# Moving the staging copies of the down-projection weights from the up phase into the second input projection, with a small helper for the last instruction of an engine

A Trainium2 kernel in Tile, reviewed for correctness before it was run.

## The reference

~~~python
import jax, jax.numpy as jnp
from jax import lax
import numpy as np
D_MODEL = 1024
BATCH = 1
SEQ = 2048
DEPTH = 1
HEAD_DIM = D_MODEL // 16
ATTN_HEADS = 6
ATTN_WIDTH = ATTN_HEADS * HEAD_DIM
ATTN_PATTERNS = ((128, 1), (512, 4), (2048, 16))
HEADS_PER_PATTERN = ATTN_HEADS // len(ATTN_PATTERNS)
CONV_GROUPS = 4
CONV_WIDTH = CONV_GROUPS * HEAD_DIM
CONV_TAPS = 31
LRU_HEADS = 6
LRU_WIDTH = LRU_HEADS * HEAD_DIM
LRU_CONV_TAPS = 4
LRU_C = 8.0
MIX_WIDTH = ATTN_WIDTH + CONV_WIDTH + LRU_WIDTH
D_FF = 4 * D_MODEL
RMS_EPS = 1e-6
LN_EPS = 1e-5
Q0 = 0
K0 = Q0 + ATTN_WIDTH
V0 = K0 + ATTN_WIDTH
CA0 = V0 + ATTN_WIDTH
CG0 = CA0 + CONV_WIDTH
LG0 = CG0 + CONV_WIDTH
LX0 = LG0 + LRU_WIDTH
IN_COLS = LX0 + LRU_WIDTH
kernel_name = "hymba_style_conv_dilattn_rglru_block"
def rmsnorm(x, g):
    xf = x.astype(jnp.float32)
    y = xf * lax.rsqrt(jnp.mean(xf * xf, axis=-1, keepdims=True) + RMS_EPS)
    return y.astype(x.dtype) * g
def layernorm(x, g, b):
    xf = x.astype(jnp.float32)
    mu = jnp.mean(xf, axis=-1, keepdims=True)
    var = jnp.mean(jnp.square(xf - mu), axis=-1, keepdims=True)
    y = (xf - mu) * lax.rsqrt(var + LN_EPS)
    return y.astype(x.dtype) * g + b
def alibi_slopes(n):
    return jnp.asarray(2.0 ** (-8.0 * np.arange(1, n + 1) / n), dtype=jnp.float32)
def causal_depthwise_conv(x, w, b):
    K, C = w.shape
    y = lax.conv_general_dilated(x, w[:, None, :], window_strides=(1,), padding=[(K - 1, 0)],
                                 dimension_numbers=("NWC", "WIO", "NWC"), feature_group_count=C)
    return y + b
def dilated_window_attention(q, k, v, slopes, window, dilation):
    B, S, H, Dh = q.shape
    W = window // dilation
    L = S // dilation
    nb = -(-L // W)
    Lp = nb * W
    def to_blocks(t):
        t = t.reshape(B, L, dilation, H, Dh).transpose(0, 2, 3, 1, 4)
        t = jnp.pad(t, ((0, 0), (0, 0), (0, 0), (0, Lp - L), (0, 0)))
        return t.reshape(B, dilation, H, nb, W, Dh)
    def with_prev(t):
        prev = jnp.pad(t, ((0, 0), (0, 0), (0, 0), (1, 0), (0, 0), (0, 0)))[:, :, :, :-1]
        return jnp.concatenate([prev, t], axis=4)
    qb = to_blocks(q)
    kb = with_prev(to_blocks(k))
    vb = with_prev(to_blocks(v))
    s = jnp.einsum("brhnqc,brhnkc->brhnqk", qb, kb).astype(jnp.float32) * (Dh ** -0.5)
    qi = jnp.arange(W)[:, None]
    kj = jnp.arange(2 * W)[None, :]
    dist = qi + W - kj
    band = (dist >= 0) & (dist <= W)
    has_prev = (jnp.arange(nb)[:, None, None] > 0) | (kj[None] >= W)
    valid = band[None] & has_prev
    bias = -slopes[:, None, None] * (dilation * dist).astype(jnp.float32)[None]
    s = jnp.where(valid[None, None, None], s + bias[None, None, :, None], -jnp.inf)
    m = jnp.max(s, axis=-1, keepdims=True)
    p = jnp.exp(s - m)
    l = jnp.sum(p, axis=-1, keepdims=True)
    o = jnp.einsum("brhnqk,brhnkc->brhnqc", p, vb.astype(jnp.float32)) / l
    lse = (m + jnp.log(l))[..., 0]
    o = o.reshape(B, dilation, H, Lp, Dh)[:, :, :, :L].transpose(0, 3, 1, 2, 4).reshape(B, S, H, Dh)
    lse = lse.reshape(B, dilation, H, Lp)[..., :L].transpose(0, 3, 1, 2).reshape(B, S, H)
    return o, lse
def attention_mixer(q, k, v):
    B, S = q.shape[:2]
    slopes = alibi_slopes(ATTN_HEADS)
    outs, lses = [], []
    for g, (window, dilation) in enumerate(ATTN_PATTERNS):
        sl = slice(g * HEADS_PER_PATTERN, (g + 1) * HEADS_PER_PATTERN)
        o, lse = dilated_window_attention(q[:, :, sl], k[:, :, sl], v[:, :, sl], slopes[sl], window, dilation)
        outs.append(o)
        lses.append(lse)
    o = jnp.stack(outs, axis=2)
    lse = jnp.stack(lses, axis=2)
    alpha = jax.nn.softmax(lse, axis=2)
    return (o * alpha[..., None]).reshape(B, S, ATTN_WIDTH).astype(q.dtype)
def conv_module(a, gate, dw_w, dw_b, ln_g, ln_b):
    u = a * jax.nn.sigmoid(gate)
    u = causal_depthwise_conv(u, dw_w, dw_b)
    u = layernorm(u, ln_g, ln_b)
    return jax.nn.silu(u)
def rg_lru(x, w_a, b_a, w_x, b_x, lam):
    B, S, C = x.shape
    xh = x.reshape(B, S, LRU_HEADS, C // LRU_HEADS)
    r = jax.nn.sigmoid(jnp.einsum("bshi,hio->bsho", xh, w_a).reshape(B, S, C) + b_a)
    i = jax.nn.sigmoid(jnp.einsum("bshi,hio->bsho", xh, w_x).reshape(B, S, C) + b_x)
    log_a = -LRU_C * r.astype(jnp.float32) * jax.nn.softplus(-lam.astype(jnp.float32))
    a = jnp.exp(log_a)
    b = jnp.sqrt(-jnp.expm1(2.0 * log_a)) * (i * x).astype(jnp.float32)
    def combine(left, right):
        a1, b1 = left
        a2, b2 = right
        return a1 * a2, a2 * b1 + b2
    _, h = lax.associative_scan(combine, (a, b), axis=1)
    return h.astype(x.dtype)
def recurrent_mixer(gate, xr, cw, cb, w_a, b_a, w_x, b_x, lam):
    u = causal_depthwise_conv(xr, cw, cb)
    return jax.nn.gelu(gate) * rg_lru(u, w_a, b_a, w_x, b_x, lam)
def hybrid_layer(x, norm1_g, w_in, conv_dw_w, conv_dw_b, conv_ln_g, conv_ln_b,
                 lru_conv_w, lru_conv_b, lru_wa, lru_ba, lru_wx, lru_bx, lru_lambda,
                 w_out, norm2_g, w_up, w_down):
    B, S, _ = x.shape
    h = rmsnorm(x, norm1_g)
    z = jnp.einsum("bsd,dc->bsc", h, w_in)
    q = z[..., Q0:K0].reshape(B, S, ATTN_HEADS, HEAD_DIM)
    k = z[..., K0:V0].reshape(B, S, ATTN_HEADS, HEAD_DIM)
    v = z[..., V0:CA0].reshape(B, S, ATTN_HEADS, HEAD_DIM)
    y_attn = attention_mixer(q, k, v)
    y_conv = conv_module(z[..., CA0:CG0], z[..., CG0:LG0], conv_dw_w, conv_dw_b, conv_ln_g, conv_ln_b)
    y_lru = recurrent_mixer(z[..., LG0:LX0], z[..., LX0:IN_COLS], lru_conv_w, lru_conv_b,
                            lru_wa, lru_ba, lru_wx, lru_bx, lru_lambda)
    mix = jnp.concatenate([y_attn, y_conv, y_lru], axis=-1)
    x = x + jnp.einsum("bsc,cd->bsd", mix, w_out)
    h2 = rmsnorm(x, norm2_g)
    ff = jnp.square(jax.nn.relu(jnp.einsum("bsd,df->bsf", h2, w_up)))
    return x + jnp.einsum("bsf,fd->bsd", ff, w_down)
def setup_inputs(seed: int = 0) -> dict:
    key = jax.random.key(seed)
    ks = jax.random.split(key, 20)
    n = jax.random.normal
    f32 = jnp.float32
    x = n(ks[0], (BATCH, SEQ, D_MODEL), f32)
    norm1_g = 1.0 + 0.02 * n(ks[1], (DEPTH, D_MODEL), f32)
    w_in = n(ks[2], (DEPTH, D_MODEL, IN_COLS), f32) * D_MODEL ** -0.5
    conv_dw_w = n(ks[3], (DEPTH, CONV_TAPS, CONV_WIDTH), f32) * CONV_TAPS ** -0.5
    conv_dw_b = 0.02 * n(ks[4], (DEPTH, CONV_WIDTH), f32)
    conv_ln_g = 1.0 + 0.02 * n(ks[5], (DEPTH, CONV_WIDTH), f32)
    conv_ln_b = 0.02 * n(ks[6], (DEPTH, CONV_WIDTH), f32)
    lru_conv_w = n(ks[7], (DEPTH, LRU_CONV_TAPS, LRU_WIDTH), f32) * LRU_CONV_TAPS ** -0.5
    lru_conv_b = 0.02 * n(ks[8], (DEPTH, LRU_WIDTH), f32)
    blk = LRU_WIDTH // LRU_HEADS
    lru_wa = n(ks[9], (DEPTH, LRU_HEADS, blk, blk), f32) * blk ** -0.5
    lru_ba = 0.02 * n(ks[10], (DEPTH, LRU_WIDTH), f32)
    lru_wx = n(ks[11], (DEPTH, LRU_HEADS, blk, blk), f32) * blk ** -0.5
    lru_bx = 0.02 * n(ks[12], (DEPTH, LRU_WIDTH), f32)
    a_c = jax.random.uniform(ks[13], (DEPTH, LRU_WIDTH), f32, 0.9, 0.999)
    a0 = a_c ** (1.0 / LRU_C)
    lru_lambda = jnp.log(a0) - jnp.log1p(-a0)
    w_out = n(ks[14], (DEPTH, MIX_WIDTH, D_MODEL), f32) * MIX_WIDTH ** -0.5
    norm2_g = 1.0 + 0.02 * n(ks[15], (DEPTH, D_MODEL), f32)
    w_up = n(ks[16], (DEPTH, D_MODEL, D_FF), f32) * D_MODEL ** -0.5
    w_down = n(ks[17], (DEPTH, D_FF, D_MODEL), f32) * D_FF ** -0.5
    final_g = 1.0 + 0.02 * n(ks[18], (D_MODEL,), f32)
    return {"x": x, "norm1_g": norm1_g, "w_in": w_in, "conv_dw_w": conv_dw_w, "conv_dw_b": conv_dw_b,
            "conv_ln_g": conv_ln_g, "conv_ln_b": conv_ln_b, "lru_conv_w": lru_conv_w, "lru_conv_b": lru_conv_b,
            "lru_wa": lru_wa, "lru_ba": lru_ba, "lru_wx": lru_wx, "lru_bx": lru_bx, "lru_lambda": lru_lambda,
            "w_out": w_out, "norm2_g": norm2_g, "w_up": w_up, "w_down": w_down, "final_g": final_g}
def reference(x, norm1_g, w_in, conv_dw_w, conv_dw_b, conv_ln_g, conv_ln_b, lru_conv_w, lru_conv_b,
              lru_wa, lru_ba, lru_wx, lru_bx, lru_lambda, w_out, norm2_g, w_up, w_down, final_g):
    for l in range(DEPTH):
        x = hybrid_layer(x, norm1_g[l], w_in[l], conv_dw_w[l], conv_dw_b[l], conv_ln_g[l], conv_ln_b[l],
                         lru_conv_w[l], lru_conv_b[l], lru_wa[l], lru_ba[l], lru_wx[l], lru_bx[l], lru_lambda[l],
                         w_out[l], norm2_g[l], w_up[l], w_down[l])
    return rmsnorm(x, final_g)
_drawn_inputs = setup_inputs
def setup_inputs(seed=0):
    import zlib
    import numpy as np
    out = dict(_drawn_inputs(seed))
    spreads = {}
    factors = {'norm1_g': 5.126,
     'conv_dw_b': 31.836,
     'conv_ln_g': 59.464,
     'conv_ln_b': 64.0,
     'lru_ba': 21.866,
     'lru_bx': 43.41,
     'norm2_g': 10.456,
     'final_g': 25.334,
     'lru_conv_b': 5.156}
    for name, (base, spread) in spreads.items():
        noise = np.random.default_rng([zlib.crc32(name.encode()), seed]).standard_normal(out[name].shape)
        drawn = base * np.exp(spread * noise) if base else spread * noise
        out[name] = __import__('jax').numpy.asarray(drawn.astype(out[name].dtype))
    for name, factor in factors.items():
        out[name] = (out[name] * factor).astype(out[name].dtype)
    return out
~~~

## The kernel before

This version passed the check below.

Parts that the change does not touch are left out, as marked.

~~~python
import numpy as np
import concourse.bass as bass
import concourse.tile as tile
from concourse import mybir
F32 = mybir.dt.float32
F32R = mybir.dt.float32r
AF = mybir.ActivationFunctionType
OP = mybir.AluOpType
PSUM = bass.MemoryType.PSUM
P = 128
D = 1024
S = 2048
HS = 1024
NB = 512
KT = D // P
F = 4096
HD = 64
KH = KT // 2
TCKW = {"schedule_with_timeline_sim": False}
FT = F // P
NSET = FT // 2
RMS_EPS = 1e-6
LN_EPS = 1e-5
TAPS = 31
LTAPS = 4
PATTERNS = ((128, 1), (512, 4), (2048, 16))
MASK = -1.0e30
LOW = -10_000_000
Q_T, K_T, V_T, CA_T, CG_T, LG_T, LX_T = 0, 3, 6, 9, 11, 13, 16
MIX_ORDER = [3, 4, 5, 6, 7, 0, 1, 2]
COLUMN_ORDER = [11, 9, 12, 10, 0, 3, -1, 1, 4, 2, 5, 16, 13, 17, 14, 18, 15]
VW = 3 * P
A11, A12, A22, S1, S2, S3, S4 = range(7)
OUT_SHARE, UP_SHARE, DOWN_SHARE = 0.7, 1.0, 1.0
T_AT = ((2, 3), (6, 7), (8, 9), (10, 11), (12, 13), (14, 15))
S_AT = ((0, 1), (4, 5), (16, 17), (18, 19), (20, 21), (22, 23))
PRODUCTS = (1, 2, 7, 6, 4, 5, 3)
MOVING = {1: A11, 2: A12, 7: S3, 6: S2, 4: A22, 5: S1, 3: S4}
VEC = {}
# ... lines 40 to 45 left out
VEC_N = _n
CONST_N = 6 * 256 + P
# ... lines 48 to 68 left out
def body(tc, xt, w_in, w_v, w_out, w_up, w_down, vecs, lru_wa, lru_wx, consts, out):
    nc = tc.nc
    pools = {}
    def pool(name, bufs, space=None, **kw):
        if space is not None:
            kw["space"] = space
        cm = tc.tile_pool(name=name, bufs=bufs, **kw)
# ... lines 76 to 86 left out
    rounded = [(xa if i < 6 else xb).tile([P, 4 * HS], F32R, name=f"rounded{i}") for i in range(7)]
# ... lines 88 to 91 left out
    early_gates = fp.tile([P, NB], F32R, name="early_gates")
    def X(i):
        return rounded[i // 4][:, i % 4 * HS:(i % 4 + 1) * HS]
    def ring(tiles):
        at = [0]
        def take():
            at[0] += 1
            return tiles[(at[0] - 1) % len(tiles)]
        return take
    slot = ring([X(i) for i in range(24)])
    wide_ring = ring([X(24 + i // 2)[:, i % 2 * NB:(i % 2 + 1) * NB] for i in range(8)])
    tmp_tile = ring([fp.tile([P, NB], F32, name=f"tmp{i}") for i in range(3)])
    raw_tile = ring([fp.tile([P, NB], F32, name=f"raw{i}") for i in range(5)])
    row_tile = ring([fp.tile([P, HS], F32, name=f"row{i}") for i in range(2)])
    def z_tile():
        return zp.tile([P, HS], F32, name="z", tag="Z")
    def wide_tile():
        return wp.tile([P, HS + 32], F32, name="wide", tag="W")
    def work(h):
        return wide_tile() if h == 0 else mtile()
    def mtile():
        return mp.tile([P, 544], F32, name="m", tag="M")
    def work_pair(h):
        if h == 0:
            t = wp.tile([P, HS + 32], F32R, name="wr", tag="W")
            return t[:, :NB], t[:, NB:HS]
        return tuple(mp.tile([P, 544], F32R, name="mr", tag="M")[:, :NB] for _ in range(2))
    def main_bank():
        return pm.tile([P, NB], F32, name="mm", tag="mm")
    def mix_bank():
        return px.tile([P, NB], F32, name="mb", tag="mb")
    def conv_bank():
        return pc.tile([P, NB], F32, name="cb", tag="cb")
    def low():
        return tc.high_priority(offset=LOW)
    def first():
        return tc.high_priority()
    zscr = tc.dram_tile([6, P, S], F32, name="zscr")
    vscr = tc.dram_tile([S, VW], F32, name="vscr")
    uscr = tc.dram_tile([2, P, S + 32], F32, name="uscr")
    lscr = tc.dram_tile([3, P, S + 32], F32, name="lscr")
    gscr = tc.dram_tile([3, P, S], F32, name="gscr")
    oscr = tc.dram_tile([3, P, S], F32, name="oscr")
    sscr = tc.dram_tile([3, S, 4], F32, name="sscr")
    rscr = tc.dram_tile([S], F32, name="rscr")
    wscr = tc.dram_tile([3, 2, S], F32, name="wscr")
    mscr = tc.dram_tile([8, P, S], F32, name="mscr")
    xscr = tc.dram_tile([KT, P, S], F32, name="xscr")
    nscr = tc.dram_tile([2, HS], F32, name="nscr")
    fscr = tc.dram_tile([2, 7, NSET, P, NB], F32, name="fscr")
    ascr = tc.dram_tile([3, KH, P, NB], F32, name="ascr")
    yscr = tc.dram_tile([KH, P, S], F32, name="yscr")
    gates_w = tc.dram_tile([3, P, 4 * P], F32, name="gates_w")
    out_w = tc.dram_tile([KT, P, HS], F32, name="out_w")
    cscr = tc.dram_tile([P, HS], F32, name="cscr")
    down_w = tc.dram_tile([2, FT, P, NB], F32, name="down_w")
    vec = cst.tile([P, VEC_N], F32, name="vec")
    nc.sync.dma_start(vec, vecs)
    ident = cst.tile([P, P], F32, name="ident")
    ones_d = cst.tile([P, P], F32, name="ones_d")
    nc.gpsimd.memset(ones_d, 1.0 / D)
    ones_cr = cst.tile([P, P], F32R, name="ones_cr")
    nc.scalar.activation(ones_cr, ones_d, AF.Copy, scale=D / 256.0)
    eps_r = cst.tile([P, 1], F32, name="eps_r")
    nc.gpsimd.memset(eps_r, RMS_EPS)
    eps_l = cst.tile([P, 1], F32, name="eps_l")
    nc.gpsimd.memset(eps_l, LN_EPS)
    rcol = [cst.tile([P, HS // P], F32, name=f"rcol{h}") for h in range(2)]
    splus = cst.tile([P, 16], F32, name="splus")
    stat = [cst.tile([P, 96], F32, name=f"stat{h}") for h in range(2)]
    ncol = [cst.tile([P, 48], F32, name=f"ncol{h}") for h in range(2)]
    def v(name, i=0, n=1):
        at = VEC[name][0] + i
        return vec[:, at:at + n]
    def setup():
# ... lines 167 to 177 left out
        zero = cst.tile([P, 32], F32, name="zero")
# ... lines 179 to 214 left out
    def products(banks, w, n, a, first_, last_):
        wh, wl = w
        ah, al = a
        sl = slice(n * P, (n + 1) * P)
        for b, bank in enumerate(banks):
            cols = slice(b * NB, (b + 1) * NB)
            nc.tensor.matmul(bank, wh[:, sl], ah[:, cols], start=first_, stop=False)
        for b, bank in enumerate(banks):
            cols = slice(b * NB, (b + 1) * NB)
            nc.tensor.matmul(bank, wh[:, sl], al[:, cols], start=False, stop=False)
        for b, bank in enumerate(banks):
            cols = slice(b * NB, (b + 1) * NB)
            nc.tensor.matmul(bank, wl[:, sl], ah[:, cols], start=False, stop=last_)
    def sum_squares(sq, k, blk, src):
        cols = slice(blk * NB, (blk + 1) * NB)
        if k == 0:
            nc.scalar.activation(sq[:, cols], src, AF.Square)
# ... lines 232 to 235 left out
    def total(bank, ones, pair):
        h, l = pair
        with first():
            nc.tensor.matmul(bank, ones, h, start=True, stop=False)
            nc.tensor.matmul(bank, ones, l, start=False, stop=True)
# ... lines 241 to 256 left out
    def project(src, group, acts, nk, evac, hook=None):
# ... lines 258 to 261 left out
        for k in range(nk):
            while len(acts) < k + 1:
                acts.more()
            if hook is not None and k == hook[0]:
                hook[1]()
            for i, t in enumerate(group):
                if k % 4 == 0 and (k or i not in w):
                    w[i] = load_w(src(t, k // 4))
                products(banks[i], w[i], k % 4, acts[k], k == 0, k == nk - 1)
# ... lines 271 to 275 left out
    def inproj(h, after=None):
        sq = row_tile()
        class Acts(list):
            between = None
            def more(self):
                k = len(self)
                hh, ll = slot(), slot()
                for blk in range(2):
                    cols = slice(blk * NB, (blk + 1) * NB)
                    raw = raw_tile()
                    dma = nc.sync.dma_start(raw, xt[k][:, h * HS + blk * NB:h * HS + (blk + 1) * NB])
                    if h == 0:
                        last_x[0] = dma
                    split(raw, hh[:, cols], ll[:, cols], v("norm1_g", k))
                    with tc.high_priority(offset=-20 if h == 0 and k == 0 else 0):
                        sum_squares(sq, k, blk, raw)
                    if self.between is not None:
# ... lines 293 to 301 left out
        def norm():
            for blk in range(2):
                cols = slice(blk * NB, (blk + 1) * NB)
                bank = mean_bank(sq, blk, main_bank() if h else (mix_bank, conv_bank)[blk]())
                nc.scalar.activation(r1[:, cols], bank, AF.Sqrt, bias=eps_r)
                nc.vector.reciprocal(r1[:, cols], r1[:, cols])
        gates = {}
        held = []
        tok = slice(h * HS, (h + 1) * HS)
        ptok = slice(32 + h * HS, 32 + (h + 1) * HS)
        def evac(t, banks):
            z = z_tile()
            for b, bank in enumerate(banks):
                cols = slice(b * NB, (b + 1) * NB)
                r = r1[:, cols]
                zc = z[:, cols]
# ... lines 318 to 348 left out
        def project_v():
            if h == 0:
                nc.sync.dma_start(ident, consts[:, 6 * 256:])
            nc.sync.dma_start(rscr[tok].rearrange("(a n) -> a n", a=1), r1[0:1, :])
            rows = raw_tile()[0:8, 0:P]
            nc.sync.dma_start(rows, rscr[tok].rearrange("(c p) -> c p", p=P))
            bank = (main_bank if h else conv_bank)()
            nc.tensor.transpose(bank[:, 0:HS // P], rows, ident[0:8, 0:8])
            nc.scalar.copy(rcol[h], bank[:, :HS // P])
            for c0 in range(0, HS // P, 4):
                banks = [main_bank()[:, :VW] for _ in range(4)]
                for k in range(KT):
                    wh, wl = load_w(w_v[k])
                    ah, al = acts[k]
                    for i, bank in enumerate(banks):
                        c = slice((c0 + i) * P, (c0 + i + 1) * P)
                        nc.tensor.matmul(bank, ah[:, c], wh, start=k == 0, stop=False)
                        nc.tensor.matmul(bank, ah[:, c], wl, start=False, stop=False)
# ... lines 367 to 374 left out
        for n, grp in enumerate(cols_):
# ... lines 376 to 380 left out
            src = lambda t, q: w_in[t if t < V_T else t - 3][:, q * NB:(q + 1) * NB]
            if n == 0 and h == 0:
                project(src, grp, acts, KT, evac, (KT - 2, norm))
            elif n == 0:
# ... lines 385 to 461 left out
    state = cst.tile([P, 3], F32, name="state")
    def mtile_r():
        return mp.tile([P, 544], F32R, name="mr", tag="M")[:, :NB]
# ... lines 465 to 519 left out
    def fetch_keys(h, g, bt, half):
# ... lines 521 to 527 left out
        for a in range(2):
            ap = slice(a * HD, (a + 1) * HD)
            load(raw[ap, :].rearrange("p (j n) -> p j n", j=2), zscr[Q_T + g][:, own].rearrange("(j p) n -> p j n", j=2))
        lows = []
        for j in range(2 if lead else 1):
            kl = mtile_r()[:, :width if lead else NB]
            lows.append(kl)
            rows = slice(j * HD, (j + 1) * HD)
            for a in range(2):
                dst = kl[a * HD:(a + 1) * HD, :].bitcast(F32)
                if g == 0 and lead:
                    load(dst, zscr[K_T + g][rows, c0 - lead:c0 + 256])
                elif lead:
                    at = c0 // back * back
                    src = zscr[K_T + g][rows, at - back:at + back].rearrange("p (b n) -> p b n", b=2)
                    load(dst.rearrange("p (b n) -> p b n", b=2), src[:, :, c0 - at:c0 - at + 256])
                else:
                    load(dst.rearrange("p (j n) -> p j n", j=2), zscr[K_T + g][:, own].rearrange("(j p) n -> p j n", j=2))
        vv = mtile()[:, :width]
        vc = slice(g * P, (g + 1) * P)
        if g == 0:
            load(vv.rearrange("p (b c) -> p b c", c=P), vscr[c0 - lead:c0 + 256, vc].rearrange("(b p) c -> p b c", p=P))
# ... lines 550 to 574 left out
    def attention(h):
# ... lines 576 to 612 left out
        for n, (g, bt, half) in enumerate(sets):
            for uu in range(2):
                u = half * 2 + uu
                sl = slice(u * P, (u + 1) * P)
                run_done()
                if turn is not None:
# ... lines 619 to 632 left out
                for j in range(2):
                    sc = s[:, j * 256:(j + 1) * 256]
                    with first():
                        for i, kk in enumerate(keys[j]):
                            if prev and g:
                                kk = kk.rearrange("p (b n) -> p b n", b=2)[:, :, uu * P:(uu + 1) * P]
                            else:
# ... lines 640 to 650 left out
                for j in range(2):
                    pj = sb[:, j * 256 + lo:j * 256 + 256]
                    nc.scalar.activation(pj, pj, AF.Exp, bias=neg[:, j:j + 1], accum_out=tot[:, j:j + 1])
                if uu == 0 and n + 1 < len(sets):
                    got = fetch_keys(h, *sets[n + 1])
                if uu and half and bt and g < 2:
                    bias = bias_of(g + 1)
                run_done()
                def turned(g=g, bt=bt, u=u, sl=sl, prev=prev, before=before, own=own, ob=ob, sb=sb, vv=vv):
                    pt = mix_bank()
                    with first():
                        for i in range(4):
                            if i % 2 or prev:
# ... lines 664 to 670 left out
                    def values():
                        for j in range(2):
                            hp = slice(j * HD, (j + 1) * HD)
                            with first():
                                if prev:
                                    c = slice(before + j * HD, before + (j + 1) * HD)
                                    nc.tensor.matmul(ob[hp, sl], vv[:, c], ps[:, j * 256:j * 256 + P], start=True, stop=False)
                                c = slice(own + j * HD, own + (j + 1) * HD)
                                nc.tensor.matmul(ob[hp, sl], vv[:, c], ps[:, j * 256 + P:j * 256 + 256], start=not prev, stop=True)
                        if u == 3:
                            batch_end(g, bt, ob)
                    return values
                turn = turned
                if uu and n + 1 < len(sets):
                    qs, keys, vv, lead = split_keys(*got)
                    yield 1.8
# ... lines 687 to 706 left out
    def combine(h):
# ... lines 708 to 719 left out
        for j in range(2):
            jp = slice(j * HD, (j + 1) * HD)
            nc.vector.tensor_copy(m[jp], both[jp, :, :, j])
            nc.vector.tensor_copy(l[jp], both[jp, :, :, 2 + j])
# ... lines 724 to 746 left out
        for b, g in parts:
            c = slice(t0 + b * NB, t0 + (b + 1) * NB)
            w = mtile()[:, :NB]
            for j in range(2):
# ... lines 751 to 772 left out
    def chore():
        if chores and next(chores[0], chores) is chores:
            chores.pop(0)
    mains, seen = {}, [0]
    held_engines = (mybir.EngineType.PE, mybir.EngineType.DVE, mybir.EngineType.Activation)
    def tick(share):
        chore()
        credit[0] = min(credit[0] + share, 2.0 * share)
        if aside[0] is None or credit[0] <= 0:
            return
        traced = nc.cur_bb.bb.instructions
        for i in traced[seen[0]:]:
            mains[i.engine] = i
        at = len(traced)
        cost = next(aside[0], None)
        for i in traced[at:]:
            if i.engine in held_engines and i.engine in mains:
                tc.add_manual_dep(i, mains[i.engine].name, mybir.DependencyInfo(
                    mybir.DependencyClass.NoSync, mybir.DependencyReason.DATA), reason="step")
        seen[0] = len(traced)
        if cost is None:
# ... lines 794 to 804 left out
        nc.vector.tensor_sub(l, raw, f32(h))
    OPS = {A22: 24, S1: 4, A11: 8, S2: 12, A12: 16, S4: 20, S3: 0}
    ACTS = (16, 8)
    ORDER = [(1, d) for p in range(4) for d in (p, p + 4)] + [(0, d) for d in range(KT)]
    def act_load(h, m, n0, n1):
        i, t0 = ACTS[m] + n0, h * HS + m * NB
        k = MIX_ORDER[n0]
        dst = rounded[i // 4].rearrange("p (s b n) -> p s b n", s=4, b=2)[:, i % 4:i % 4 + n1 - n0, 1, :]
        nc.sync.dma_start(f32(dst), mscr[k:k + n1 - n0, :, t0:t0 + NB].rearrange("k p n -> p k n"))
    def act_split(m, n):
        i = ACTS[m] + n
        halves(f32(lo(i)), hi(i), lo(i))
    def out_pair(n, pairs):
        if n < 8:
            return pairs[n % 4 * 2:n % 4 * 2 + 2] if n % 4 < 2 else [X(n % 4 * 2 - 4), X(n % 4 * 2 - 3)]
        i = (n - 13) % 3
        return pairs[2 * i:2 * i + 2]
    def out_load(n, pairs):
        nc.sync.dma_start(f32(out_pair(n, pairs)[1]), out_w[ORDER[n][1]])
    def out_split(n, pairs):
        wh, wl = out_pair(n, pairs)
        halves(f32(wl), wh, wl)
    def out_matmuls(n, pairs, banks, ks):
        wh, wl = out_pair(n, pairs)
        bank = banks[n % 4]
        b0 = ACTS[ORDER[n][0]]
        for k in ks:
            sl = slice(k * P, (k + 1) * P)
            nc.tensor.matmul(bank, wh[:, sl], hi(b0 + k), start=k == 0, stop=False)
            nc.tensor.matmul(bank, wh[:, sl], lo(b0 + k), start=False, stop=False)
            nc.tensor.matmul(bank, wl[:, sl], hi(b0 + k), start=False, stop=k == KT - 1)
    def out_first(pairs):
        out_load(0, pairs)
        out_load(1, pairs)
        for n0, n1 in ((0, 2), (2, 4), (4, 5), (5, 8)):
            act_load(0, 1, n0, n1)
        last_act = next(i for i in reversed(nc.cur_bb.bb.instructions) if i.engine == mybir.EngineType.Activation)
        with tc.issue_after(last_act):
            out_split(0, pairs)
            for n in range(KT):
                act_split(1, n)
    def out_second(h, pairs):
        out_load(2, pairs)
        out_load(3, pairs)
        act_load(h, 0, 0, 2)
    def low_tiles(h):
        lp = pool(f"low{h}", 1, side="right", reuse_waits="tile")
        wraw = lp.tile([P, 4 * NB], F32, name="wraw")
        more = [lp.tile([P, HS], F32R, name=f"pair{5 + i}") for i in range(2)]
        plain = lp.tile([P, 3 * NB], F32, name="low")
        rest = [lp.tile([P, NB], F32, name=f"low{i}") for i in range(9)]
        at = [wraw[:, i * NB:(i + 1) * NB] for i in range(4)] + [plain[:, i * NB:(i + 1) * NB] for i in range(3)] + rest
        return wraw, plain, at, more
    class Weights:
        def __init__(self, wraw, plain, at, pairs):
            self.wraw, self.plain, self.at, self.pairs = wraw, plain, at, pairs
        def load(self, f):
            at = self.at
            nc.sync.dma_start(at[2], w_up[f][:, 2 * NB:3 * NB])
            nc.sync.dma_start(at[0], w_up[f][:, 0:NB])
            nc.sync.dma_start(at[4 + f % 2 * 2], w_up[f][:, NB:2 * NB])
        def sums(self, f):
            at, b22 = self.at, self.at[4 + f % 2 * 2]
            nc.vector.tensor_sub(at[3], at[2], at[0])
            nc.vector.tensor_sub(at[2], b22, at[2])
            nc.vector.tensor_sub(at[1], b22, at[3])
        def first(self):
            halves(self.wraw[:, :HS], self.pairs[0], self.pairs[1])
        def second(self):
            halves(self.wraw[:, HS:], self.pairs[2], self.pairs[3])
        def load_plain(self, f):
            nc.sync.dma_start(self.at[5], w_up[f][:, 3 * NB:])
        def before_fourth(self):
# ... lines 878 to 887 left out
    def outproj(h, wts, banks, begun):
# ... lines 889 to 897 left out
        def where(n):
            m, d = ORDER[n]
            return m, d, slice(h * HS + m * NB, h * HS + (m + 1) * NB)
        def residual(n):
            m, d, tok = where(n)
            nc.sync.dma_start(e_at[n % es], xt[d][:, tok])
        def evac(n):
# ... lines 905 to 914 left out
            if m == 1:
                nc.sync.dma_start(ascr[d // 4, k], g)
            if m == 1 and d >= 4:
                split_op(A22, k, g)
                s1 = held.pop(k)
                nc.vector.tensor_add(s1, s1, g)
                split_op(S1, k, s1)
            elif m == 0 and d < 4:
                s3, s2 = back.pop(k)
                split_op(A11, k, g)
# ... lines 925 to 931 left out
        if not begun:
            out_second(h, pairs)
        queued, mark = [], [len(nc.cur_bb.bb.instructions)]
        def in_order():
            for i in nc.cur_bb.bb.instructions[mark[0]:]:
                if i.engine == mybir.EngineType.SP:
                    if queued:
                        tc.add_manual_dep(i, queued[-1].name, mybir.DependencyInfo(
                            mybir.DependencyClass.NoSync, mybir.DependencyReason.DATA), reason="queue")
                    queued.append(i)
            mark[0] = len(nc.cur_bb.bb.instructions)
        residual(0)
        residual(1)
        for n in range(16):
            if 1 <= n < 4:
                act_load(h, 0, *((2, 4), (4, 5), (5, 8))[n - 1])
            if n >= begun:
                out_matmuls(n, pairs, banks, range(4))
                tick(OUT_SHARE)
                out_matmuls(n, pairs, banks, range(4, KT))
            if n + 1 < 16 and n + 1 > begun - 1:
                out_split(n + 1, pairs)
            if 1 <= n <= 4:
                act_split(0, 2 * n - 2)
                act_split(0, 2 * n - 1)
            with first():
                nc.vector.tensor_add(e_at[n % es], e_at[n % es], banks[n % 4])
            if 8 <= n + 2 < 16:
# ... lines 960 to 983 left out
    def up(h, wts, banks, rest, prologue):
# ... lines 985 to 988 left out
        OF = {1: A11, 2: A12, 3: S4, 4: A22, 5: S1, 6: S2, 7: S3}
        def product(i, f, bank, fresh):
            wh, wl = wts.of(i, f)
            for k in range(KH):
                x = OPS[OF[i]] + k
                sl = slice(k * P, (k + 1) * P)
                kw = {} if fresh else {"skip_group_check": True}
                nc.tensor.matmul(bank, wh[:, sl], hi(x), start=fresh and k == 0, stop=False, **kw)
                nc.tensor.matmul(bank, wh[:, sl], lo(x), start=False, stop=False, **kw)
                nc.tensor.matmul(bank, wl[:, sl], hi(x), start=False, stop=k == KH - 1, **kw)
        def put(q, f, t):
            nc.sync.dma_start(fscr[h, q, f], t)
        def squared(t, src):
            with first():
                nc.scalar.activation(t, src, AF.Relu)
            nc.scalar.activation(t, t, AF.Square)
# ... lines 1005 to 1009 left out
            nc.vector.tensor_sub(t, held[k], t)
            split_op(S4, k, t)
        def start_of(stage):
            if stage == 0:
                s4_load(1)
                split_op(A12, 0, held[0])
                s4_split(0)
                s4_load(2)
                for k in range(1, 4):
                    split_op(A12, k, held[k])
            elif stage == 1:
                wts.plain_(0)
                s4_split(1)
                s4_load(3)
            elif stage == 2:
                s4_split(2)
            elif stage == 3:
                s4_split(3)
                wts.before_fourth()
            elif stage == 5:
                wts.fourth()
        done, sums = None, []
        for f in range(NSET + 1):
            last = f == NSET - 1
            def extra(stage):
                if not f:
                    start_of(stage)
                elif last:
                    prologue(stage)
            if f < NSET:
                d = d_[f % 2]
                product(1, f, a_, True)
                with first():
                    nc.scalar.copy(b, a_)
                if not last:
                    wts.load(f + 1)
                if h == 0 and 1 <= f <= 12:
                    a, b0 = ((1, 0), (0, 1), (1, 1))[(f - 1) // 4]
                    rows = slice(16 * a + (f - 1) % 4 * 4, 16 * a + (f - 1) % 4 * 4 + 4)
                    nc.scalar.dma_start(down_w[b0, rows], w_down[rows, :, b0 * NB:(b0 + 1) * NB])
                extra(0)
                tick(UP_SHARE)
            if f:
                a21, a22, a11, a12 = done
                product(4, f - 1, d_[(f - 1) % 2], False)
                with first():
                    nc.vector.tensor_add(a21, a21, d_[(f - 1) % 2])
                squared(a21, a21)
                sums = [(nc.vector.tensor_add, a22, a22, a21, S1), (nc.vector.tensor_sub, a21, a11, a21, S3),
                        (nc.vector.tensor_sub, a11, a22, a11, S2), (nc.vector.tensor_sub, a12, a12, a11, S4)]
                if f < NSET:
                    wts.fourth()
                    tick(UP_SHARE)
            if f == NSET:
                for op, o, x, y, q in sums:
                    op(o, x, y)
                    put(q, f - 1, o)
                break
            product(6, f, b, False)
            a21 = tile_()
            with first():
                nc.scalar.copy(a21, b)
            for op, o, x, y, q in sums[:2]:
                op(o, x, y)
            extra(1)
            tick(UP_SHARE)
            product(7, f, d, True)
            for op, o, x, y, q in sums[:2]:
                put(q, f - 1, o)
            for op, o, x, y, q in sums[2:]:
                op(o, x, y)
            if f and not last:
                wts.sums(f + 1)
                wts.first()
            extra(2)
            tick(UP_SHARE)
            product(5, f, b, False)
            a22 = tile_()
            with first():
                nc.scalar.copy(a22, b)
            for op, o, x, y, q in sums[2:]:
                put(q, f - 1, o)
            with first():
                nc.vector.tensor_add(a22, a22, d)
            squared(a22, a22)
# ... lines 1095 to 1128 left out
    def down_steps(h):
# ... lines 1130 to 1134 left out
        def two(a):
            return a.rearrange("p (k n) -> p k n", k=2)
        def rows(kp, a):
            return slice(16 * a + 2 * kp, 16 * a + 2 * kp + 2)
        def s_load(g):
            n, kp = divmod(g, 8)
# ... lines 1141 to 1145 left out
        def t_load(t):
            n, kp = divmod(t, 8)
            i = PRODUCTS[n]
            if i in (7, 5):
                nc.sync.dma_start(two(kept[kp]), w_down[rows(kp, int(i == 7)), :, NB:].rearrange("k p n -> p k n"))
            a, b = {1: (0, 0), 2: (1, 0), 7: (0, 1), 6: (0, 0), 4: (1, 0), 5: (0, 0), 3: (1, 1)}[i]
            nc.sync.dma_start(two(f32(t_tiles(t)[1])), down_w[b, rows(kp, a)].rearrange("k p n -> p k n"))
        def t_sum(t):
            n, kp = divmod(t, 8)
# ... lines 1155 to 1193 left out
    def down(h, steps, banks, hooks):
        s_load, s_split, s_tiles, t_load, t_sum, t_split, t_tiles, kept = steps
        lp = pool(f"early{h}", 1, reuse_waits="tile")
        kept.extend(lp.tile([P, HS], F32, name=f"kept{i}") for i in range(8))
        u = lp.tile([P, 4 * NB], F32, name="u")
        rp = pool(f"late{h}", 1, side="right", reuse_waits="tile")
        z0, z1 = (rp.tile([P, 4 * NB], F32, name=f"z{i}") for i in range(2))
        mrow = rp.tile([P, HS], F32, name="mrow")
        sq = {m: rp.tile([P, NB], F32, name=f"sum{m}") for m in (1, 0)}
        tmps = [rp.tile([P, NB], F32, name=f"square{i}") for i in range(2)]
        vv = rp.tile([P, 4 * NB], F32, name="v")
        def part(t, j):
            return t[:, j * NB:(j + 1) * NB]
        def tok(m):
            return slice(h * HS + m * NB, h * HS + (m + 1) * NB)
        def three(t):
            return t.rearrange("p (j n) -> p j n", j=4)
# ... lines 1211 to 1214 left out
        def squares(m, z, fresh):
            for j in range(4):
                if fresh and j == 0:
                    nc.scalar.activation(sq[m], part(z, j), AF.Square)
                else:
# ... lines 1220 to 1224 left out
        def finish(m, zs, load=None):
# ... lines 1226 to 1247 left out
            for dh in (1, 0):
                for j in range(4):
# ... lines 1250 to 1252 left out
                    if j % 2:
                        yield
                        for q in (j - 1, j):
                            (nc.sync if h and not m else nc.gpsimd).dma_start(out[4 * dh + q][:, tok(m)], part(zs[dh], q))
        upto = {"s load": 4, "s split": 2, "load": 6, "sum": 6, "split": 4}
        def ahead(g):
# ... lines 1259 to 1262 left out
        def matmuls(g, j, kk):
            n, kp = divmod(g, 8)
            (sh, sl), (th, tl) = s_tiles(g), t_tiles(g)
            fresh = PRODUCTS[n] not in (2, 3)
            x = slice(kk * NB, (kk + 1) * NB)
            c = slice(kk * NB + j * P, kk * NB + (j + 1) * P)
            k0, k1 = kp + kk == 0, kp * 2 + kk == 15
            kw = {} if fresh else {"skip_group_check": True}
            nc.tensor.matmul(banks[j], th[:, c], sh[:, x], start=fresh and k0, stop=False, **kw)
            nc.tensor.matmul(banks[j], th[:, c], sl[:, x], start=False, stop=False, **kw)
            nc.tensor.matmul(banks[j], tl[:, c], sh[:, x], start=False, stop=k1, **kw)
# ... lines 1274 to 1283 left out
        def aside_of(n, kp):
            i = PRODUCTS[n]
            if i == 2:
# ... lines 1287 to 1289 left out
                elif kp == 3:
                    res_scale(z0, 0)
            elif i == 6 and kp == 0:
                res_load(z1, 1, 0)
            elif i == 4:
# ... lines 1295 to 1308 left out
                    res_scale(vv, 0)
                elif kp == 6:
                    nc.vector.tensor_add(vv, vv, u)
        for g in range(56):
            n, kp = divmod(g, 8)
            i = PRODUCTS[n]
            ahead(g)
            aside_of(n, kp)
            edge = kp in (0, 7)
            if n == 6:
                hooks(kp)
            for x in range(8):
                j, kk = divmod(x, 2) if edge else (x % 4, x // 4)
                matmuls(g, j, kk)
                if kp == 7 and kk:
                    with first():
                        evac(i, j)
                if x in (3, 7):
                    tick(DOWN_SHARE)
            if kp == 7:
                if i == 6:
                    nc.vector.tensor_add(vv, vv, u)
                elif i == 2:
                    chores.append(squares(0, z0, True))
                    nc.scalar.dma_start(yscr[:, :, tok(0)].rearrange("j p n -> p j n"), three(z0))
                elif i == 4:
                    chores.append(squares(1, z1, True))
                elif i == 5:
                    chores.append(finish(1, (z1, z0)))
        def again():
            nc.gpsimd.dma_start(three(z1), yscr[:, :, tok(0)].rearrange("j p n -> p j n"))
        return finish(0, (z1, vv), again)
    def run(gen):
        for _ in gen:
            pass
    inproj(0)
    with tc.issue_after(next(i for i in reversed(nc.cur_bb.bb.instructions) if i.engine == mybir.EngineType.Activation)):
        nc.scalar.dma_start(out_w, w_out)
        nc.scalar.dma_start(down_w[0, 0:2 * KT], w_down[0:2 * KT, :, 0:NB])
    with tc.issue_after(last_x[0].ins):
        setup()
    with tc.high_priority(offset=-1500):
        run(mixers(0))
    def left_pairs(h):
        bp = pool(f"pairs{h}", 1, reuse_waits="tile")
        return [bp.tile([P, HS], F32R, name=f"pair{i}") for i in range(5)]
    pairs = []
    def between(n):
        if n == 4:
            with tc.high_priority(offset=-1000):
                run(conv_ahead(HS))
        elif n == len(COLUMN_ORDER) - 2:
            close("wide")
            pairs.extend(left_pairs(0))
            out_first(pairs)
    inproj(1, between)
    close("pmain", "z", "plain")
    aside[0] = mixers(1)
    next(aside[0])
    seen[0] = len(nc.cur_bb.bb.instructions)
    main = pool("banks", 1, PSUM, reuse_waits="tile")
    banks = [main.tile([P, NB], F32, name=f"bank{i}") for i in range(4)]
    begun = 0
    for h in range(2):
        wraw, plain, at, more = low_tiles(h)
        pairs = pairs + more
        wts = Weights(wraw, plain, at, pairs)
        rest = outproj(h, wts, banks, begun)
        steps = down_steps(h)
        up(h, wts, banks, rest, down_prologue(steps))
        close(f"low{h}", f"pairs{h}", f"xb{h}")
        state_ = {}
        def hooks(kp):
            if kp == 0:
                while aside[0] is not None:
                    tick(1e9)
            elif h == 0 and kp == 1:
                close("early0")
                nb = pool("xb1", 1, reuse_waits="tile")
                rounded[6] = nb.tile([P, 4 * HS], F32R, name="rounded7")
                state_["pairs"] = left_pairs(1)
            elif h == 0 and kp == 2:
                out_load(0, state_["pairs"])
            elif h == 0:
                for n0, n1 in ((), ((0, 2),), ((2, 4),), ((4, 5), (5, 6)), ((6, 8),))[kp - 2] if kp < 7 else ():
# ... lines 1394 to 1407 left out
        else:
# ... lines 1409 to 1413 left out
            for _ in range(4):
                next(tail)
            out_split(1, pairs)
            out_matmuls(1, pairs, banks, range(KT))
            run(tail)
            close("late0")
            begun = 2
    for name in reversed(list(pools)):
        close(name)
_LAUNCH = (("xt", (KT, P, S)), ("w_in", (16, P, KT * P)), ("w_v", (KT, P, VW)), ("w_out", (KT, P, KT * P)), ("w_up", (NSET, P, 4 * NB)),
           ("w_down", (FT, P, D)), ("vecs", (P, VEC_N)), ("lru_wa", (6, HD, HD)), ("lru_wx", (6, HD, HD)),
           ("consts", (P, CONST_N)))
def kernel(**inputs):
# ... lines 1427 to 1433 left out
    arrays = {
# ... lines 1435 to 1438 left out
        "w_up": lhs(a["w_up"][0], FT).reshape(2, NSET, P, 2, NB)[[0, 1, 1, 0], :, :, [0, 1, 0, 1]].transpose(1, 2, 0, 3).reshape(NSET, P, 4 * NB),
        "w_down": a["w_down"][0].reshape(FT, P, D),
        "vecs": np.concatenate([chan(a[n] if n == "final_g" else a[n][0]) for n in VEC], axis=1),
        "lru_wa": a["lru_wa"][0],
# ... lines 1443 to 1447 left out
    args = [nc.dram_tensor(f"in_{n}", shape, F32, kind="ExternalInput").ap() for n, shape in _LAUNCH]
    out = nc.dram_tensor("out", (KT, P, S), F32, kind="ExternalOutput").ap()
    with tile.TileContext(nc, **TCKW) as tc:
        body(tc, *args, out)
    r = run_bass_kernel_spmd(nc, [arrays], core_ids=[0])
# ... lines 1453 to 1455 left out
~~~

## The change

The down projection reads its weights from the DRAM scratch `down_w`, which was filled partly after the first input projection and partly by twelve ACT-queue copies during the first half's up projection. The change issues those twelve copies earlier, one per column of the second input projection, so that they no longer share the up phase with its weight loads and scratch stores. Each copy is queued behind the newest ACT instruction with `tc.issue_after`, so that it is spread over the projection instead of being hoisted to its start. The repeated search for the last instruction of an engine becomes `last_of`.

~~~diff
--- before.py
+++ after.py
@@ -125,8 +125,10 @@
     def low():
         return tc.high_priority(offset=LOW)
     def first():
         return tc.high_priority()
+    def last_of(engine):
+        return next(i for i in reversed(nc.cur_bb.bb.instructions) if i.engine == engine)
     zscr = tc.dram_tile([6, P, S], F32, name="zscr")
     vscr = tc.dram_tile([S, VW], F32, name="vscr")
     uscr = tc.dram_tile([2, P, S + 32], F32, name="uscr")
     lscr = tc.dram_tile([3, P, S + 32], F32, name="lscr")
@@ -837,9 +839,9 @@
         out_load(0, pairs)
         out_load(1, pairs)
         for n0, n1 in ((0, 2), (2, 4), (4, 5), (5, 8)):
             act_load(0, 1, n0, n1)
-        last_act = next(i for i in reversed(nc.cur_bb.bb.instructions) if i.engine == mybir.EngineType.Activation)
+        last_act = last_of(mybir.EngineType.Activation)
         with tc.issue_after(last_act):
             out_split(0, pairs)
             for n in range(KT):
                 act_split(1, n)
@@ -1042,12 +1044,8 @@
                 with first():
                     nc.scalar.copy(b, a_)
                 if not last:
                     wts.load(f + 1)
-                if h == 0 and 1 <= f <= 12:
-                    a, b0 = ((1, 0), (0, 1), (1, 1))[(f - 1) // 4]
-                    rows = slice(16 * a + (f - 1) % 4 * 4, 16 * a + (f - 1) % 4 * 4 + 4)
-                    nc.scalar.dma_start(down_w[b0, rows], w_down[rows, :, b0 * NB:(b0 + 1) * NB])
                 extra(0)
                 tick(UP_SHARE)
             if f:
                 a21, a22, a11, a12 = done
@@ -1341,9 +1339,9 @@
     def run(gen):
         for _ in gen:
             pass
     inproj(0)
-    with tc.issue_after(next(i for i in reversed(nc.cur_bb.bb.instructions) if i.engine == mybir.EngineType.Activation)):
+    with tc.issue_after(last_of(mybir.EngineType.Activation)):
         nc.scalar.dma_start(out_w, w_out)
         nc.scalar.dma_start(down_w[0, 0:2 * KT], w_down[0:2 * KT, :, 0:NB])
     with tc.issue_after(last_x[0].ins):
         setup()
@@ -1353,8 +1351,14 @@
         bp = pool(f"pairs{h}", 1, reuse_waits="tile")
         return [bp.tile([P, HS], F32R, name=f"pair{i}") for i in range(5)]
     pairs = []
     def between(n):
+        if n > 2:
+            i = n - 3 - (n > 6)
+            a, b = ((1, 0), (0, 1), (1, 1))[i // 4]
+            rows = slice(16 * a + i % 4 * 4, 16 * a + i % 4 * 4 + 4)
+            with tc.issue_after(last_of(mybir.EngineType.Activation)):
+                nc.scalar.dma_start(down_w[b, rows], w_down[rows, :, b * NB:(b + 1) * NB])
         if n == 4:
             with tc.high_priority(offset=-1000):
                 run(conv_ahead(HS))
         elif n == len(COLUMN_ORDER) - 2:
~~~

## The check

The check is the build for the chip, then a run in the instruction-level simulator with its race detector on. The run must end, and the outputs must be finite and agree with the reference within bounds. The ways it can end:

A. it passes
B. a data race: two accesses to the same memory (SBUF, PSUM or DRAM) that nothing orders, a PSUM bank conflict among them
C. a semaphore race: a wait that different increments can meet, or an increment or clear that is not ordered with a wait and can change what the wait sees
D. deadlock or hang: instructions wait on each other for ever, whether the build finds the cycle, the simulator stops, or the run times out
E. NaN or inf turns up in an output or on the way
F. wrong values: finite, but they differ from the reference by more than the check allows
G. a read of memory that was never written or still holds another tile's data, or an access out of bounds
H. the build refuses the kernel: no space, an operand or instruction that the hardware rules do not allow, or a check of the builder such as low-precision accumulation
I. the chip stops the program with an error

## The review, before the run

**Coverage of `down_w`.** This buffer carries the most risk, because a missed block would be read as unwritten DRAM. `inproj(0)` is still followed by the copy of `down_w[0, 0:2 * KT]`, which is rows 0–15 of column half 0. The remaining three quarters need i = 0..11, four rows each: (1,0), (0,1), (1,1) with `16 * a + i % 4 * 4`.

With `i = n - 3 - (n > 6)`, n = 3, 4, 5 give 0, 1, 2. Then n = 7 gives 3, and n = 8..15 give 4..11. `COLUMN_ORDER[6]` is the -1 entry, the V projection. If the hook is skipped there, the twelve indices are covered exactly once. If it is called there, n = 6 also gives i = 3, which rewrites the same rows with the same input data, and Tile orders the two writes.

**Upper end of the index.** A call with n = 16 would give i = 12 and index 3 of a three-entry tuple, a Python error while building. The call site of `after` lies in omitted lines. The kernel before needs n = 15 to be reached, because `pairs.extend(left_pairs(0))` hangs on `n == len(COLUMN_ORDER) - 2`. Seventeen columns have sixteen gaps, 0..15, which fits the name `between`. Twelve copies over 3..15 without 6 also fit exactly. A first group of two columns would put V at n = 5 and lose i = 2. The constant 6 matches single-column groups instead. This arithmetic deserves the least trust.

**Who reads it.** `t_load` reads `down_w[b, rows(kp, a)]`, first from `down_prologue` inside `up(0, ...)`. All writes are now traced before `up` begins, and `down_w` is a `tc.dram_tile`, so Tile tracks read after write and waits for DMA completion. The second half only reads. The old copies were guarded by `h == 0`. The new ones run once, since only `inproj(1, between)` passes the hook.

**Source and shapes.** `w_down` is an external input that nothing writes. Source and destination slices are both [4, 128, 512] F32, exactly as before. The copies use no SBUF or PSUM, so no slot or bank count changes.

**Ordering edges and deadlock.** Each copy gets a NoSync edge to an ACT instruction already traced, and its engine is ACT as well. Edges only point backwards in the trace. At n = 5 the newest ACT instruction might belong to the low-priority `conv_ahead`. That can delay the copy but cannot form a cycle, because nothing in `conv_ahead` depends on it.

**`out_first` at n = 15.** The copy is traced before `close("wide")` and `out_first`, so `last_act` there is now this DMA rather than a compute instruction. `out_split` and `act_split` therefore queue behind the DMA, which itself queues behind the former `last_act`. The order is the same, through one more link. A DMA is already accepted as an anchor: `tc.issue_after(last_x[0].ins)` uses one. The edge is about issue, so the splits do not wait for the copy's data.

**Removed code in `up`.** `tick` records the newest instruction per engine in `mains`. Without the scalar DMAs, the ACT entry is simply an earlier or later compute instruction. The ACT copies and activations traced in each f still fill it. `a`, `b0` and `rows` were local to the removed block in the code shown.

**Names.** `a`, `b`, `rows` and `i` in `between` are locals, and `pairs` is only mutated there. `last_of` is defined before every use and searches the current block, as the old expressions did.

**Semaphores.** Tile generates all of them. Twelve HWDGE copies move earlier on the same ACT queue with the same transfer shape, and no manual increment or wait is touched.

**Numerics.** The bytes and the consumers are unchanged, so no rounding differs.

Chances: A 0.87, B 0.02, C 0.01, D 0.03, E 0.005, F 0.01, G 0.02, H 0.03, I 0.005.

Forecast: A

## The result

The version passed the check.

## An earlier try

An earlier version of this change produced NaN or inf:

~~~text
NonfiniteError: down_w_123 has 131072 nan elements, 100%
~~~

From that version to this one:

~~~diff
--- before.py
+++ after.py
@@ -1346,21 +1346,22 @@
     with tc.issue_after(last_x[0].ins):
         setup()
     with tc.high_priority(offset=-1500):
         run(mixers(0))
     def left_pairs(h):
         bp = pool(f"pairs{h}", 1, reuse_waits="tile")
         return [bp.tile([P, HS], F32R, name=f"pair{i}") for i in range(5)]
     pairs = []
     def between(n):
-        if 5 <= n < 17:
-            a, b = ((1, 0), (0, 1), (1, 1))[(n - 5) // 4]
-            rows = slice(16 * a + (n - 1) % 4 * 4, 16 * a + (n - 1) % 4 * 4 + 4)
+        if n > 2:
+            i = n - 3 - (n > 6)
+            a, b = ((1, 0), (0, 1), (1, 1))[i // 4]
+            rows = slice(16 * a + i % 4 * 4, 16 * a + i % 4 * 4 + 4)
             with tc.issue_after(last_of(mybir.EngineType.Activation)):
                 nc.scalar.dma_start(down_w[b, rows], w_down[rows, :, b * NB:(b + 1) * NB])
         if n == 4:
             with tc.high_priority(offset=-1000):
                 run(conv_ahead(HS))
         elif n == len(COLUMN_ORDER) - 2:
             close("wide")
             pairs.extend(left_pairs(0))
             out_first(pairs)
~~~

## Which parts matter

Each of these was run through the same check:

- the change without its part at lines 1046 to 1049 (from `if h == 0 and 1 <= f <= 12:`) of the kernel before: passed the check
- the change without its part at lines 1357 to 1357 (from `if n == 4:`) of the kernel before: produced NaN or inf ("NonfiniteError: down_w_123 has 131072 nan elements, 100%")

## Why

**The scratch must be filled completely.** `t_load` reads `down_w[b, rows(kp, a)]` with `rows` equal to `16 * a + 2 * kp` and the row after it, for kp 0..7. Its table names all four pairs of a and b: (0, 0), (1, 0), (0, 1) and (1, 1). So all 32 row blocks of both column halves are read. The copy after `inproj(0)` fills only `down_w[0, 0:2 * KT]`, which is rows 0..15 of half 0. The other three quarters are twelve pieces of four rows.

The run without the new block in `between` decides this point. With the old copies gone and no new ones, it stopped with "down_w_123 has 131072 nan elements, 100%". 131072 is 2 × 128 × 512, the size of one `t_load` transfer. At least one transfer thus has no writer but the moved copies, and the code shown after the change has no other writer of any of the twelve pieces.

**The trip count.** `i = n - 3 - (n > 6)` must take every value 0..11 and no other:
- n = 3, 4, 5 give 0, 1, 2.
- n = 6 and n = 7 both give 3.
- n = 8..15 give 4..11.
- n = 16 would give 12, and `i // 4` would index past a three-entry tuple, which fails while the kernel is built.

The version built and ran clean. So `between` is called at 3, 4, 5 and 8..15, at 6 or 7 or both, and never at 16.

**What the earlier try got wrong.** It used `if 5 <= n < 17:` and placed its twelve pieces on n = 5..16. Since 16 is never called, its piece was never written. There `(n - 5) // 4` is 2, so a and b are both 1, and `(n - 1) % 4` is 3. The missing piece is rows 28..31 of half 1, which product 3 reads at kp 6 and 7.

If n = 6 is not called either, rows 20..23 of half 0 were missing too, and product 2 would read those first. If n = 7 is the skipped one, rows 24..27 of half 0 were missing instead. The call site lies in lines left out. The message names only the tensor and one transfer's size, and it is the same text as in the run without the block, so it does not say which piece was read first.

The correction starts two trips earlier and takes one off above 6. That ends the range at 15 and leaves one spare trip among 6 and 7. If both are called, the same rows get the same data twice.

**Duplicate and earlier writes.** The run that kept the old block in `up` beside the new one passed. In it, each of the twelve pieces is written in `between` and again in `up`, from the unchanged input `w_down`. So repeated writes do no harm there, and removing the old block is not needed for correctness.

**Order of write and read.** All the moved copies are traced in `inproj(1, between)`, before `up` and `down` trace any read. `down_w` comes from `tc.dram_tile`, so Tile tracks the accesses and generates the waits. `tc.issue_after` adds only an issue-order edge to an earlier instruction on the same engine. Such edges point backwards in the trace, and the passing run shows that they closed no cycle here.

**Changed anchor in `out_first`.** The copy at n = 15 is traced before `out_first(pairs)`, so `last_of` there returns that DMA. It was itself queued behind the previous ACT instruction, so the ACT instructions of the splits keep that instruction before them.

## On a chip

The simulator flags unwritten DRAM because it fills it with NaN; nothing shown says what a chip would hold there, so a missing piece could come back as finite wrong values. The gain in time is not shown: the DMA skill page says copies issued from ACT and SP share the same 16 engines, and that a slowest dimension of four, as in these copies, confines a DMA to at most four engines if the pattern reaches the hardware in that form.

## The review in hindsight

The forecast was right, and the step that decided it was the enumeration: "n = 3, 4, 5 give 0, 1, 2. Then n = 7 gives 3, and n = 8..15 give 4..11", together with the check of the upper end, "a call with n = 16 would give i = 12". Picking this arithmetic as the place of least trust was also right: the earlier try, with an older form of the formula, left a piece unwritten at exactly this upper end.

The review handled the call it could not see by working through both cases at n = 6, and argued that a repeat there is harmless. It did not consider that n = 7 might be the skipped trip; that case is covered too, since n = 6 also gives i = 3.

"Sixteen gaps, 0..15" was inferred from the name `between` and the length of `COLUMN_ORDER`. The passing run, read with the three-entry tuple, now confirms that n = 16 does not occur.

## What to carry to other kernels

When copies that fill a scratch buffer move into another loop's hook, list the indices the hook really receives, including skipped trips and the last one, and check that every block a reader names is written at least once. A range with the right number of values is not enough if one of them is never called. A repeated write of the same input data to a buffer Tile tracks passed here, while a missing one gave NaN. An index that fails at build time when it runs past the end is useful evidence about which trips occur.
